# A change to a kernel

A Trainium2 kernel in raw Bass. Each change is traced through the code before it is run; then its result is given, and at the end why.

## The inputs

From the reference program:

~~~python
D_MODEL = 1024
BATCH = 1
SEQ = 1024
DEPTH = 1
D_RNN = 512
N_RNN_BLOCKS = 8
RNN_BLOCK = D_RNN // N_RNN_BLOCKS
CONV_WIDTH = 4
LRU_C = 8.0
N_HEADS = 8
HEAD_DIM = 64
D_ATTN = N_HEADS * HEAD_DIM
N_IDX_HEADS = 8
IDX_DIM = 64
MAX_TOPK = 256
Q_BLOCK = 128
D_MIX = D_RNN + D_ATTN
SPLITS = (D_RNN, D_RNN, D_ATTN, HEAD_DIM, HEAD_DIM, D_ATTN, N_IDX_HEADS * IDX_DIM, IDX_DIM, N_IDX_HEADS)
D_IN = sum(SPLITS)
EPS = 1e-6
kernel_name = "hymba_rglru_dsa_adaln_block"
_drawn_inputs = setup_inputs
def setup_inputs(seed: int = 0) -> dict:
    key = jax.random.key(seed)
    ks = jax.random.split(key, 16)
    f32 = jnp.float32
    x = jax.random.normal(ks[0], (BATCH, SEQ, D_MODEL), f32)
    c = jax.random.normal(ks[1], (BATCH, D_MODEL), f32)
    norm_g = 1.0 + 0.02 * jax.random.normal(ks[2], (DEPTH, D_MODEL), f32)
    ada_w = jax.random.normal(ks[3], (DEPTH, D_MODEL, 3 * D_MODEL), f32) * (0.5 * D_MODEL ** -0.5)
    ada_b = 0.02 * jax.random.normal(ks[4], (DEPTH, 3 * D_MODEL), f32)
    w_in = jax.random.normal(ks[5], (DEPTH, D_MODEL, D_IN), f32) * (D_MODEL ** -0.5)
    conv_w = jax.random.normal(ks[6], (DEPTH, CONV_WIDTH, D_RNN), f32) * (CONV_WIDTH ** -0.5)
    conv_b = 0.02 * jax.random.normal(ks[7], (DEPTH, D_RNN), f32)
    lru_wx = jax.random.normal(ks[8], (DEPTH, N_RNN_BLOCKS, RNN_BLOCK, RNN_BLOCK), f32) * (RNN_BLOCK ** -0.5)
    lru_bx = 0.02 * jax.random.normal(ks[9], (DEPTH, D_RNN), f32)
    lru_wa = jax.random.normal(ks[10], (DEPTH, N_RNN_BLOCKS, RNN_BLOCK, RNN_BLOCK), f32) * (RNN_BLOCK ** -0.5)
    lru_ba = 0.02 * jax.random.normal(ks[11], (DEPTH, D_RNN), f32)
    a_c = jax.random.uniform(ks[12], (DEPTH, D_RNN), f32, 0.9, 0.999)
    a0 = a_c ** (1.0 / LRU_C)
    lru_a = jnp.log(a0) - jnp.log1p(-a0)
    w_out = jax.random.normal(ks[13], (DEPTH, D_MIX, D_MODEL), f32) * (D_MIX ** -0.5)
    final_g = 1.0 + 0.02 * jax.random.normal(ks[14], (D_MODEL,), f32)
    return {"x": x, "c": c, "norm_g": norm_g, "ada_w": ada_w, "ada_b": ada_b, "w_in": w_in,
            "conv_w": conv_w, "conv_b": conv_b, "lru_wx": lru_wx, "lru_bx": lru_bx,
            "lru_wa": lru_wa, "lru_ba": lru_ba, "lru_a": lru_a, "w_out": w_out, "final_g": final_g}
def setup_inputs(seed=0):
    import zlib
    import numpy as np
    out = dict(_drawn_inputs(seed))
    spreads = {}
    factors = {'norm_g': 8.0, 'conv_b': 3.405, 'lru_bx': 39.484, 'lru_ba': 41.867, 'final_g': 8.875}
    for name, (base, spread) in spreads.items():
        noise = np.random.default_rng([zlib.crc32(name.encode()), seed]).standard_normal(out[name].shape)
        drawn = base * np.exp(spread * noise) if base else spread * noise
        out[name] = __import__('jax').numpy.asarray(drawn.astype(out[name].dtype))
    for name, factor in factors.items():
        out[name] = (out[name] * factor).astype(out[name].dtype)
    return out
~~~

## The kernel

This version passes the check below. Parts that the changes do not touch are left out, as marked.

~~~python
from contextlib import ExitStack
import concourse.bass as bass
from concourse import mybir
F32 = mybir.dt.float32
F32R = mybir.dt.float32r
BF16 = mybir.dt.bfloat16
I32 = mybir.dt.int32
P = 128
S = 1024
D = 1024
KC = D // P
NT = S // P
HALF = 512
HD = 64
NH = 8
D_RNN = 512
CT = D_RNN // P
CONV = 4
LRU_C = 8.0
TOPK = 256
EPS = 1e-6
BIG = 3.0e38
MOD_GROUPS = [(0, 3), (3, KC)]
SEARCH_BITS = 31
UNROLL = 5
COL = dict(xr=0, gr=512, q=1024, kv=1536, ga=1664, qi=2176, kiwi=2688)
D_IN = 2760
TILES = [("kiwi", 0, 72)] + [("qi", p, P) for p in range(4)]
for _ct in range(CT):
    TILES += [("xr", _ct, P), ("gr", _ct, P)]
TILES += [("ga", _ct, P) for _ct in range(3)]
TILES += [("kv", 0, P), ("gate", 0, P)] + [("q", p, P) for p in range(4)] + [("ga", 3, P)]
NJ = len(TILES)
J = {(kind, n): j for j, (kind, n, _) in enumerate(TILES)}
SLAB = {}
for _j, (_kind, _n, _w) in enumerate(TILES):
    if _kind != "gate":
        SLAB[_j] = len(SLAB)
SLAB_TILE = {w: j for j, w in SLAB.items()}
NW = len(SLAB)
PICK = [2, 7, 6, 5, 4, 3]
EARLY = 2
ACT_COLS = (1, 2, 3)
EARLY_UNIT = 17
SEARCHES_PER_TILE = 4
UNITS = [(i, h) for a, b in ((7, 2), (6, 3), (5, 4)) for h in range(NH) for i in (a, b)]
def keys_of(i):
    return (i + 1) * P
SCORE_OFF = {i: sum(keys_of(t) for t in range(2, i)) for i in range(2, NT)}
BIAS_OFF = {i: sum(keys_of(t) for t in range(i)) for i in range(NT)}
RAW_KINDS = ("kiwi", "qi", "ga", "kv", "q")
RAW_USE = [j for j, t in enumerate(TILES) if t[0] in RAW_KINDS]
HALVES = [j for j in RAW_USE if TILES[j][0] != "ga"]
QS = [j for j in RAW_USE if TILES[j][0] in ("qi", "q")]
ATT = [1, 0, 7, 6, 5, 4, 3, 2]
LAG_T = 1
LAG_PV = LAG_T + 2
LAG_O = LAG_T + 3
LAG_Y = LAG_T + 10
LAG_OUT = LAG_T + 12
LAST_STEP = 64 + LAG_OUT
MASK_STEPS = {2 * n + 1: PICK.index(i) for n, i in enumerate(ATT[2:])}
OUT_START = 17
PIECES = {g: [2 * (g - OUT_START), 2 * (g - OUT_START) + 1] for g in range(OUT_START, 2 * OUT_START - LAG_OUT)}
PIECES.update({g: [g - LAG_OUT] for g in range(2 * OUT_START - LAG_OUT, LAST_STEP)})
LATE_TILE = J["ga", 2]
def overlap_order():
    order = []
    ks = [(j, k) for j in range(J["xr", 0], LATE_TILE) for k in range(KC)]
    due = []
    done = 0
    for u in range(len(UNITS)):
        upto = min(len(ks), LEAD + (len(ks) - LEAD) * (u + 1) // (len(UNITS) - LAG))
        while done < upto:
            j, k = ks[done]
            kind, ct, _ = TILES[j]
            order.append(("kstep", j, k))
            done += 1
            if k == KC - 1 and kind == "xr":
                due += [(u + t // 2, "conv", ct, t) for t in range(CONV)]
            if k == KC - 1 and kind == "gr":
# ... lines 82 to 85 left out
        order.append(("idx", u))
    return order + [d[1:] for d in due]
RNN_STEPS = (5, 6, 7)
LAG = 0
LEAD = 8
OVERLAP = overlap_order()
SLOT = {}
# ... lines 93 to 98 left out
def pt_ring():
    uses = {}
    for g in range(LAST_STEP + 1):
        if g >= LAG_Y and (g - LAG_Y) % 8 == 0 and (g - LAG_Y) // 8 < NT:
            uses["Y", (g - LAG_Y) // 8, 0] = len(uses)
        if LAG_T <= g < 64 + LAG_T:
            i = ATT[(g - LAG_T) // 8]
            for b in range((keys_of(i) + HALF - 1) // HALF):
                uses["T", g - LAG_T, b] = len(uses)
    return uses
PT_USE = pt_ring()
def use_t(use):
    return sum(what == "T" and u < use for (what, n, b), u in PT_USE.items())
def last_t(g):
    return max(u for (what, n, b), u in PT_USE.items() if what == "T" and n == g)
PT_BY_USE = {u: key for key, u in PT_USE.items()}
def layer_kernel(nc, x, small, ada_w, ada_b, w_tiles, lru_wx, lru_wa, w_out, final_g, out):
    ALU = mybir.AluOpType
    ACT = mybir.ActivationFunctionType
    X = mybir.AxisListType.X
    with ExitStack() as ctx:
        def sem(name):
            return ctx.enter_context(nc.semaphore(name))
# ... lines 122 to 124 left out
        def region(size):
            at = free[0]
            free[0] += size
            assert free[0] <= end, (free[0], end)
            return at
        def sb(name, at, shape, dt=F32):
            t = nc.alloc_sbuf_tensor_at(name, shape, dt, offset=at)
            return t
        R_H = region(65536)
        ada = [sb(f"ada{k}", R_H + 8192 * k, [P, 2048]) for k in range(KC)]
# ... lines 135 to 139 left out
        R_W = region(24576)
# ... lines 141 to 147 left out
        R_Q = region(32768)
# ... lines 149 to 151 left out
        R_K = region(8192)
        key_hi = sb("key_hi", R_K, [P, S], F32R)
        key_lo = sb("key_lo", R_K + 4096, [P, S], F32R)
        R_V = region(4096)
        lru_w = sb("lru_w", R_V, [P, 2, CT, P])
        v_pair = sb("v_pair", R_V, [P, NT, P], F32R)
        R_S = region(4 * sum(keys_of(i) for i in range(2, NT)))
# ... lines 159 to 163 left out
        R_B = region(2 * sum(keys_of(i) for i in range(NT)))
# ... lines 165 to 168 left out
        R_R = region(12288)
# ... lines 170 to 185 left out
        R_YR = region(16384)
        R_GA = region(16384)
        xt = sb("xt", R_YR, [P, KC, S])
        yr = sb("yr", R_YR, [P, CT, S])
        yr_lo = sb("yr_lo", R_YR, [P, CT, S], F32R)
        ga = sb("ga", R_GA, [P, 4, S])
        R_G = region(4096)
        rnn = {}
# ... lines 194 to 207 left out
        def tiny(n, dt=F32):
            used[0] += n
            assert used[0] <= 224
            t = tinies[:, used[0] - n:used[0]]
            return t if dt == F32 else t.bitcast(dt)
        c_act = tiny(KC)
        ss = tiny(NT)
# ... lines 215 to 220 left out
        poly = tiny(12)
        lim = cst[:, 0:6]
        neg_thr = poly[:, 0:6]
        w_idx = tiny(NT * NH)
        nK = tiny(6)
        cnt = tiny(6)
        thr = tiny(6)
        cand = tiny(6)
        sign = tiny(6)
        pick = tiny(6)
        bit = tiny(6, I32)
        negmax = tiny(3)
        rsum = tiny(NH * 2)
        rinv = tiny(2)
        ssq = tiny(4)
        psum = [ctx.enter_context(nc.psum_tensor(f"bank{b}", [P, HALF], F32)) for b in range(8)]
# ... lines 237 to 290 left out
        counted_e = sem("counted_e")
        cand_a = sem("cand_a")
        cand_b = sem("cand_b")
        count_a = sem("count_a")
        count_b = sem("count_b")
        counted = sem("counted")
        narrowed = sem("narrowed")
        thr_ok = sem("thr_ok")
        compared = sem("compared")
# ... lines 300 to 332 left out
        def bank(b, w=HALF):
            return psum[b][:, 0:w]
        def prob_of(g):
            return (prob[0], prob[1], prob_late if g >= 16 else prob_early)[g % 3]
        def f32(ap):
            return ap.bitcast(F32)
        block = ctx.enter_context(nc.Block())
        @block.sync
        def _(sp):
            def load_slab(w):
                kind, n, width = TILES[SLAB_TILE[w]]
                c0 = COL[kind] + n * P
                if w >= 2:
                    sp.wait_ge(w_split, w - 1)
                src = w_tiles[:, KC * c0:KC * (c0 + width)].rearrange("p (k c) -> p k c", k=KC)
                sp.dma_start(w_raw[w % 2][:, :, 0:width], src).then_inc(w_in_s[w % 2], 16)
# ... lines 349 to 362 left out
            for j in range(NJ):
# ... lines 364 to 373 left out
                if kind in ("qi", "q"):
                    sp.wait_ge(halves_ok, halves)
                    e, o = 2 * n, 2 * n + 1
                    for dst, src in ((qs[0:64, e, :], half_hi[0:64, :]), (qs[64:128, e, :], half_lo[0:64, :]),
                                     (qs[64:128, o, :], half_hi[64:128, :]), (qs[0:64, o, :], half_lo[64:128, :])):
                        sp.dma_start(f32(dst), f32(src)).then_inc(stacked, 16)
                if kind == "ga" and n == 1:
                    sp.wait_ge(slot_done, len(SLOT))
                    sp.dma_start(ada_g[:, :, :], ada_w[:, 2 * D:3 * D].rearrange("(k p) n -> p k n", p=P)
# ... lines 383 to 409 left out
        def _(pool):
            chained = [0]
            def link(ins):
                chained[0] += 1
                ins.then_inc(pool_c, 1)
                pool.wait_ge(pool_c, chained[0])
# ... lines 416 to 426 left out
            def split_slab(w):
                pool.wait_ge(w_in_s[w % 2], 16 * (w // 2 + 1))
                width = TILES[SLAB_TILE[w]][2]
                if w >= 2:
                    pool.wait_ge(proj_done, SLAB_TILE[w - 2] + 1)
                src, hi, lo = (t[w % 2][:, :, 0:width] for t in (w_raw, w_hi, w_lo))
                link(nc.gpsimd.tensor_scalar(hi, src, 1.0, None, ALU.mult))
                nc.gpsimd.tensor_tensor(lo, src, f32(hi), ALU.subtract).then_inc(w_split, 1)
            def causal(i):
                d = score_sb[:, SCORE_OFF[i] + i * P:SCORE_OFF[i] + keys_of(i)]
                nc.gpsimd.affine_select(out=d, in_=d, compare_op=ALU.is_ge, fill=-BIG, base=0,
                                        pattern=[[-1, P]], channel_multiplier=1).then_inc(masked, 1)
            split_slab(0)
            split_slab(1)
            stacks = 0
            for j in range(NJ):
# ... lines 443 to 449 left out
                if kind == "gr":
# ... lines 451 to 454 left out
                    nc.gpsimd.tensor_tensor(gr, gr, tg, ALU.mult).then_inc(rnn_pool, 1)
                if (kind, n) in [("xr", ct) for ct in range(1, CT)] + [("ga", 0)]:
                    ct = J[kind, n] // 2 - J["xr", 0] // 2 - 1
                    th, sq = rnn["th"][:, :], rnn["s"][:, :]
# ... lines 459 to 464 left out
                    nc.gpsimd.tensor_tensor(yr[:, ct, :], yr[:, ct, :], rnn["gr"][:, :], ALU.mult).then_inc(rnn_done, 1)
                if (kind, n) == ("ga", 0):
                    pool.wait_ge(summed, len(UNITS))
                    for i in PICK[EARLY:]:
                        causal(i)
                    for i in (0, 1):
                        b = bias_sb[:, BIAS_OFF[i]:BIAS_OFF[i] + keys_of(i)]
                        link(nc.gpsimd.memset(b, 0.0))
                        nc.gpsimd.affine_select(out=b, in_=b, compare_op=ALU.is_ge, fill=BIG, base=i * P,
                                                pattern=[[-1, keys_of(i)]], channel_multiplier=1).then_inc(bias01_ok, 1)
                if kind in RAW_KINDS:
# ... lines 476 to 483 left out
                if kind in ("qi", "q"):
# ... lines 485 to 489 left out
                    nc.gpsimd.tensor_tensor(half_lo[:, :], raw[:, :], f32(half_hi[:, :]), ALU.subtract).then_inc(halves_ok, 1)
                if kind == "ga":
                    link(nc.gpsimd.tensor_scalar(raw[:, :], raw[:, :], 0.5, 0.5, ALU.mult, ALU.add))
                    nc.gpsimd.tensor_tensor(ga[:, n, :], ga[:, n, :], raw[:, :], ALU.mult).then_inc(ga_ok, 1)
                if kind == "gate":
                    pool.wait_ge(evac_done, j + 1)
# ... lines 496 to 500 left out
            def split_yr(ti):
                i = ATT[ti]
                pool.wait_ge(yr_hi_ok, ti + 1)
                t = slice(i * P, (i + 1) * P)
                nc.gpsimd.tensor_tensor(yr_lo[:, :, t], yr[:, :, t], f32(yr_hi[ti % 2][:, :, :]), ALU.subtract).then_inc(yr_ok, 1)
# ... lines 506 to 519 left out
        def _(act):
# ... lines 521 to 533 left out
            for k in range(KC):
                act.wait_ge(h_full, k + 1)
                nc.scalar.activation(h_hi[:, k, :], xt[:, k, :], ACT.Copy).then_inc(h_hi_ok, 1)
            def evacuate(j, parts=(0, 1)):
                kind, n, width = TILES[j]
                act.wait_ge(proj_done, j + 1)
                b0, b1 = proj_ps[j % 2]
                if kind in RAW_KINDS:
                    r = RAW_USE.index(j)
                    if r:
                        last = RAW_USE[r - 1]
                        if TILES[last][0] == "ga":
                            act.wait_ge(ga_ok, TILES[last][1] + 1)
                        else:
                            act.wait_ge(halves_ok, HALVES.index(last) + 1)
                    if kind == "qi" and n == 0:
                        act.wait_ge(wi_ps, 1)
                    if kind == "q" and n == 0:
                        act.wait_ge(v_ps, 1)
                        act.wait_ge(gate_ok, 1)
                if kind == "xr" and n:
                    act.wait_ge(conv_ok, CONV * n)
                    act.wait_ge(rnn_pool, 4 * n - 2)
                if kind == "gr" and n:
                    act.wait_ge(rnn_done, n)
                if kind in ("ga", "gate") and n == 0:
                    act.wait_ge(rnn_done, CT)
                if kind == "kv":
                    act.wait_ge(slot_done, len(SLOT))
                if kind in ("qi", "q") and QS.index(j):
                    act.wait_ge(stacked, 64 * QS.index(j))
                dst, off = {"xr": (xp, CONV - 1), "gr": (rnn["gr"], 0), "gate": (gate_bc, 0)}.get(kind, (raw, 0))
                for part in parts:
                    src = psum[(b0, b1)[part]]
                    t = slice(part * HALF, (part + 1) * HALF)
                    if kind == "kv":
                        nc.scalar.activation(key_hi[0:64, t], src[0:64, :], ACT.Copy, scale=-1.0)
                        nc.scalar.activation(raw[0:64, t], src[0:64, :], ACT.Copy, scale=-1.0)
                        ins = nc.scalar.activation(raw[64:128, t], src[64:128, :], ACT.Copy)
                    elif kind == "ga":
                        nc.scalar.activation(ga[:, n, t], src[:, :], ACT.Copy)
                        ins = nc.scalar.activation(raw[:, t], src[:, :], ACT.Tanh, scale=0.5)
                    else:
                        if kind == "kiwi":
                            nc.scalar.activation(key_hi[0:64, t], src[0:64, :], ACT.Copy)
                        if kind in ("qi", "q"):
                            nc.scalar.activation(half_hi[:, t], src[:, :], ACT.Copy)
                        ins = nc.scalar.activation(dst[0:width, off + part * HALF:off + (part + 1) * HALF], src[0:width, :], ACT.Copy)
                if parts[-1] == 1:
                    ins.then_inc(evac_done, 1)
            evacuate(0)
            act.wait_ge(wi_ps, 1)
            nc.scalar.activation(w_idx[:, :], psum[4][:, 0:NT * NH], ACT.Copy, scale=NH ** -0.5).then_inc(wi_ok, 1)
            for j in range(1, J["xr", 0]):
                evacuate(j)
            def take_sign(c):
                i = PICK[c]
                sc = score_sb[:, SCORE_OFF[i]:SCORE_OFF[i] + keys_of(i)]
                act.wait_ge(sign_ok, 1 if c < EARLY else 2)
                nc.scalar.activation(sc, sc, ACT.Copy, scale=sign[:, c:c + 1]).then_inc(signed, 1)
            def sum_signs(c, to):
                i = PICK[c]
                return nc.scalar.activation(to, score_sb[:, SCORE_OFF[i]:SCORE_OFF[i] + keys_of(i)], ACT.Sign,
                                            bias=cand[:, c:c + 1], scale=-1.0, accum_out=cnt[:, c:c + 1])
            def early_search(e):
                act.wait_ge(cand_e, e + 1)
                if e == 0:
                    act.wait_ge(signed, 1)
                sum_signs(1, junk_early[PICK[1]]).then_inc(count_e, 1)
            relus = 0
            for o in OVERLAP:
                if o[0] == "kstep" and o[2] == KC - 1 and TILES[o[1]][0] != "ga":
                    evacuate(o[1])
                if o[0] == "idx":
                    i, h = UNITS[o[1]]
                    slot = SLOT[o]
                    n = keys_of(i)
                    act.wait_ge(slot_done, slot + 1)
                    if relus >= 2:
                        act.wait_ge(summed, relus - 1)
                    dst = relu_sb[relus % 2]
                    for c in range(0, n, HALF):
                        w = min(HALF, n - c)
                        ins = nc.scalar.activation(dst[:, c:c + w], psum[4 + 2 * (slot % 2) + c // HALF][:, 0:w], ACT.Relu, scale=HD ** -0.5)
                    ins.then_inc(slot_free, 1)
                    relus += 1
                    if o[1] == EARLY_UNIT + 1:
                        take_sign(1)
                    if o[1] > EARLY_UNIT:
                        early_search(o[1] - EARLY_UNIT - 1)
                if o[0] == "gates":
                    ct = o[1]
                    if ct == 0:
                        act.wait_ge(stacked, 16 * 16)
                    else:
                        act.wait_ge(rnn_pool, 4 * ct)
                    for g in (0, 1):
                        slot = SLOT[o + (g,)]
                        act.wait_ge(slot_done, slot + 1)
                        dst = rnn["gx"] if g == 0 else rnn["a"]
                        for c in range(2):
                            ins = nc.scalar.activation(dst[:, c * HALF:(c + 1) * HALF], bank(4 + 2 * (slot % 2) + c), ACT.Sigmoid,
                                                       bias=sm[:, 52 + 4 * g + ct:53 + 4 * g + ct])
                        ins.then_inc(slot_free, 1)
                if o[0] == "silu":
                    act.wait_ge(conv_ok, CONV * (o[1] + 1))
                    nc.scalar.activation(tg, rnn["gr"][:, :], ACT.Sigmoid).then_inc(act_rnn, 1)
                if o[0] == "decay":
                    ct = o[1]
                    act.wait_ge(slot_free, SLOT["gates", ct, 1] + 1)
                    if ct:
                        act.wait_ge(rnn_dve, 3 * ct)
                    nc.scalar.activation(rnn["th"][:, :], rnn["a"][:, :], ACT.Tanh, scale=cst[:, 12 + ct:13 + ct]).then_inc(act_rnn, 1)
                    act.wait_ge(act_rnn, 4 * ct + 2)
                    nc.scalar.activation(rnn["a"][:, :], rnn["a"][:, :], ACT.Exp, scale=cst[:, 8 + ct:9 + ct]).then_inc(act_rnn, 1)
                if o[0] == "root":
                    nc.scalar.activation(rnn["s"][:, :], rnn["th"][:, :], ACT.Sqrt).then_inc(act_rnn, 1)
            for e in range(len(UNITS) - EARLY_UNIT - 1, SEARCH_BITS):
                early_search(e)
            def search(n):
                act.wait_ge(cand_a, n + 1)
                sum_signs(2, junk[PICK[2]]).then_inc(count_a, 1)
                act.wait_ge(cand_b, n + 1)
                sum_signs(3, junk[PICK[3]]).then_inc(count_b, 1)
            searches = 0
            for j in range(J["gr", CT - 1] + 1, NJ):
                if j < LATE_TILE - 1:
                    evacuate(j)
                    continue
                if j == LATE_TILE - 1:
                    take_sign(2)
                    take_sign(3)
                    act.wait_ge(signed, 3)
                for n in range(SEARCHES_PER_TILE if j >= LATE_TILE else 1):
                    if searches < SEARCH_BITS:
                        search(searches)
                        searches += 1
                    if n == 0 and TILES[j][:2] == ("q", 0):
                        act.wait_ge(v_ps, 1)
                        nc.scalar.activation(v_raw[:, :, :], psum[6][:, :].rearrange("p (c d) -> p c d", d=HD), ACT.Copy)
                        nc.scalar.activation(v_pair[:, :, 0:HD], psum[6][:, :].rearrange("p (c d) -> p c d", d=HD), ACT.Copy).then_inc(v_evac, 1)
                    if n == SEARCHES_PER_TILE - 2 or j == LATE_TILE - 1:
                        evacuate(j, (0,))
                evacuate(j, (1,))
            for n in range(searches, SEARCH_BITS):
                search(n)
            def compare(place):
                c = MASK_STEPS[sorted(MASK_STEPS)[place]]
                i = PICK[c]
                n = keys_of(i)
                t = bias_sb[:, BIAS_OFF[i]:BIAS_OFF[i] + n]
                nc.scalar.activation(t, score_sb[:, SCORE_OFF[i]:SCORE_OFF[i] + n], ACT.Sign, bias=neg_thr[:, c:c + 1],
                                     scale=sign[:, c:c + 1]).then_inc(compared, 1)
                act.wait_ge(compared, place + 1)
                nc.scalar.activation(above[i][:, :], t, ACT.Relu, accum_out=cnt[:, c:c + 1]).then_inc(above_ok, 1)
            act.wait_ge(thr_ok, 2)
            compare(0)
            def yr_half(ti):
                i = ATT[ti]
                if ti >= 2:
                    act.wait_ge(out_ps, 2 * (ti - 1))
                nc.scalar.activation(yr_hi[ti % 2][:, :, :], yr[:, :, i * P:(i + 1) * P], ACT.Copy).then_inc(yr_hi_ok, 1)
            masks = 0
            for g in range(LAST_STEP + 1):
                if g >= LAG_Y and (g - LAG_Y) % 8 == 0 and (g - LAG_Y) // 8 < NT:
# ... lines 699 to 744 left out
                for o in PIECES.get(g, ()):
# ... lines 746 to 748 left out
                    act.wait_ge(x1_ok, 2 * ti + half + 1)
                    if ti and not half:
                        act.wait_ge(rstd1_ok, ti)
                    if ti + half:
# ... lines 753 to 759 left out
        def _(dve):
            chained = [0]
            def link(ins):
                chained[0] += 1
                ins.then_inc(dve_c, 1)
                dve.wait_ge(dve_c, chained[0])
            dve.wait_ge(small_in, 16)
            link(nc.vector.tensor_scalar(cst[:, 16:20], sm[:, 60:64], -1.0, None, ALU.mult))
            nc.vector.tensor_tensor(cst[:, 16:20], sm[:, 60:64], cst[:, 16:20], ALU.max).then_inc(cst_ok, 1)
            dve.wait_ge(tanh_c, 1)
            link(nc.vector.scalar_tensor_tensor(c_act[:, :], c_act[:, :], 1.0, sm[:, 0:8], ALU.add, ALU.mult))
            nc.vector.tensor_scalar(c_act[:, :], c_act[:, :], 0.5, None, ALU.mult).then_inc(c_ok, 1)
            dve.wait_ge(exp_a, 1)
            e, s1, s2 = poly[:, 0:4], poly[:, 4:8], poly[:, 8:12]
            link(nc.vector.tensor_scalar(s1, e, 2.0, None, ALU.add))
            link(nc.vector.reciprocal(s1, s1))
            link(nc.vector.tensor_tensor(s1, s1, e, ALU.mult))
            link(nc.vector.tensor_tensor(s2, s1, s1, ALU.mult))
            link(nc.vector.tensor_scalar(e, s2, 1.0 / 19, None, ALU.mult))
            for n in (17, 15, 13, 11, 9, 7, 5, 3):
                link(nc.vector.scalar_tensor_tensor(e, e, 1.0 / n, s2, ALU.add, ALU.mult))
            link(nc.vector.scalar_tensor_tensor(e, e, 1.0, s1, ALU.add, ALU.mult))
            link(nc.vector.tensor_scalar(s1, sm[:, 60:64], -1.0, 0.0, ALU.mult, ALU.max))
            link(nc.vector.scalar_tensor_tensor(s1, e, 2.0, s1, ALU.mult, ALU.add))
            nc.vector.tensor_scalar(cst[:, 8:12], s1, -LRU_C, None, ALU.mult)
            nc.vector.tensor_scalar(cst[:, 12:16], s1, LRU_C / 2, None, ALU.mult).then_inc(cst_ok, 1)
            dve.wait_ge(ident_ok, 1)
            nc.vector.tensor_tensor(fold[:, :], ident[:, 0:HD], ident[:, HD:P], ALU.add).then_inc(consts_ok, 1)
            for t in range(NT):
                dve.wait_ge(rstd_ok, t + 1)
                nc.vector.tensor_scalar(x_sb[:, t, :], x_sb[:, t, :], rstd[:, t:t + 1], None, ALU.mult).then_inc(xn_ok, 1)
            for k in range(KC):
                dve.wait_ge(ada_in[k], 16)
                for n, (g0, g1) in enumerate(MOD_GROUPS):
                    v_acc, v_ada = (t[:, :].rearrange("p (b m) -> p b m", b=2)[:, :, g0 * P:g1 * P] for t in (acc, ada[k]))
                    if k == 0:
                        dve.wait_ge(c_ok, 1)
                        nc.vector.tensor_scalar(v_acc, v_ada, c_act[:, k:k + 1], None, ALU.mult).then_inc(acc_ok, 1)
                    else:
                        dve.wait_ge(acc_ok, len(MOD_GROUPS) * (k - 1) + n + 1)
                        nc.vector.scalar_tensor_tensor(v_acc, v_ada, c_act[:, k:k + 1], v_acc, ALU.mult, ALU.add).then_inc(acc_ok, 1)
            dve.wait_ge(xt_act, 2 * KC)
            for k in range(KC):
                for n, (g0, g1) in enumerate(MOD_GROUPS):
                    if k == g0:
                        dve.wait_ge(mod_ps, n + 1)
                        v_mod, v_ps, v_b = (t.rearrange("p (b k) -> p b k", b=2)[:, :, g0:g1] for t in (mod[:, :], psum[7 - n][:, 0:16], sm[:, 16:32]))
                        link(nc.vector.tensor_tensor(v_mod, v_ps, v_b, ALU.add))
                        link(nc.vector.scalar_tensor_tensor(mod[:, 8 + g0:8 + g1], mod[:, 8 + g0:8 + g1], 1.0, sm[:, 8 + g0:8 + g1], ALU.add, ALU.mult))
                nc.vector.tensor_scalar(xt[:, k, :], xt[:, k, :], mod[:, 8 + k:9 + k], mod[:, k:k + 1], ALU.mult, ALU.add).then_inc(h_full, 1)
                if k:
                    dve.wait_ge(h_hi_ok, k)
                    nc.vector.tensor_tensor(h_lo[:, k - 1, :], xt[:, k - 1, :], f32(h_hi[:, k - 1, :]), ALU.subtract).then_inc(h_lo_ok, 1)
            dve.wait_ge(h_hi_ok, KC)
            nc.vector.tensor_tensor(h_lo[:, KC - 1, :], xt[:, KC - 1, :], f32(h_hi[:, KC - 1, :]), ALU.subtract).then_inc(h_lo_ok, 1)
            dve.wait_ge(h_lo_ok, KC)
            nc.vector.memset(xp[:, 0:CONV - 1], 0.0)
            def cols(c, t):
                return t[:, c:c + 1]
            def scores(c):
                return score_sb[:, SCORE_OFF[PICK[c]]:SCORE_OFF[PICK[c]] + keys_of(PICK[c])]
            def prepare(a, b, to):
                dve.wait_ge(masked, b)
                for c in range(a, b):
                    ins = nc.vector.tensor_scalar(to[PICK[c]], scores(c), 0.0, -float(TOPK), ALU.is_ge, ALU.add, accum_out=cols(c, cnt))
                link(ins)
                link(nc.vector.tensor_scalar(pick[:, a:b], cnt[:, a:b], 0.0, None, ALU.is_ge))
                nc.vector.tensor_scalar(sign[:, a:b], pick[:, a:b], 2.0, -1.0, ALU.mult, ALU.add).then_inc(sign_ok, 1)
                for c in range(a, b):
                    n = keys_of(PICK[c])
                    ins = nc.vector.tensor_scalar(cols(c, nK), cols(c, pick), float(n - 2 * TOPK + 1), -float(n - TOPK + 1), ALU.mult, ALU.add)
                link(ins)
                for c in range(a, b):
                    if c in ACT_COLS:
                        nc.vector.tensor_scalar(cols(c, lim), cols(c, nK), 2.0, float(keys_of(PICK[c])), ALU.mult, ALU.add)
                nc.vector.memset(thr[:, a:b], 0.0)
                if a:
                    nc.vector.memset(bit[:, :], 1 << 30)
                nc.vector.memset(cand[:, a:b].bitcast(I32), 1 << 30).then_inc(cand_a if a else cand_e, 1)
                dve.wait_ge(sign_ok, 2 if a else 1)
                for c in range(a, b):
                    if c not in ACT_COLS:
                        ins = nc.vector.tensor_scalar(scores(c), scores(c), cols(c, sign), None, ALU.mult)
                if a:
                    ins.then_inc(cand_b, 1)
                    dve.wait_ge(cand_b, 1)
                else:
                    link(ins)
            def early_count(e):
                nc.vector.tensor_scalar(junk_early[PICK[0]], scores(0), cols(0, cand), cols(0, nK), ALU.is_ge, ALU.add,
                                        accum_out=cols(0, cnt)).then_inc(counted_e, 1)
            def early_update(e):
                dve.wait_ge(counted_e, e + 1)
                nc.vector.scalar_tensor_tensor(cols(0, cand), cols(0, cnt), 0.0, cols(0, cand), ALU.is_ge, ALU.mult)
                dve.wait_ge(count_e, e + 1)
                link(nc.vector.scalar_tensor_tensor(cols(1, cand), cols(1, cnt), cols(1, lim), cols(1, cand), ALU.is_le, ALU.mult))
                link(nc.vector.tensor_tensor(thr[:, 0:EARLY], thr[:, 0:EARLY], cand[:, 0:EARLY], ALU.max))
                if e < SEARCH_BITS - 1:
                    nc.vector.tensor_scalar(cand[:, 0:EARLY].bitcast(I32), thr[:, 0:EARLY].bitcast(I32), 1 << (SEARCH_BITS - 2 - e),
                                            None, ALU.bitwise_or).then_inc(cand_e, 1)
                    dve.wait_ge(cand_e, e + 2)
            dve.wait_ge(wi_ok, 1)
            sums = 0
            for o in OVERLAP:
                if o[0] == "conv":
                    ct, t = o[1:]
                    xc = rnn["xc"][:, :]
                    if t == 0:
                        dve.wait_ge(evac_done, J["xr", ct] + 1)
                        if ct:
                            dve.wait_ge(rnn_pool, 4 * ct - 3)
                        nc.vector.tensor_scalar(xc, xp[:, CONV - 1:CONV - 1 + S], sm[:, 35 + 4 * ct:36 + 4 * ct], sm[:, 48 + ct:49 + ct],
                                                ALU.mult, ALU.add).then_inc(conv_ok, 1)
                    else:
                        dve.wait_ge(conv_ok, CONV * ct + t)
                        nc.vector.scalar_tensor_tensor(xc, xp[:, t - 1:t - 1 + S], sm[:, 31 + 4 * ct + t:32 + 4 * ct + t], xc,
                                                       ALU.mult, ALU.add).then_inc(conv_ok, 1)
                if o[0] == "idx":
                    i, h = UNITS[o[1]]
                    n = keys_of(i)
                    e = o[1] - EARLY_UNIT - 1
                    if e == -1:
                        prepare(0, EARLY, junk_early)
                    if e > 0:
                        early_update(e - 1)
                    if e >= 0:
                        early_count(e)
                    dve.wait_ge(slot_free, SLOT[o] + 1)
                    dst = score_sb[:, SCORE_OFF[i]:SCORE_OFF[i] + n]
                    w = w_idx[:, i * NH + h:i * NH + h + 1]
                    src = relu_sb[sums % 2][:, 0:n]
                    if h == 0:
                        nc.vector.tensor_scalar(dst, src, w, 0.0, ALU.mult, ALU.add).then_inc(summed, 1)
                    else:
                        dve.wait_ge(summed, sums - 1)
                        nc.vector.scalar_tensor_tensor(dst, src, w, dst, ALU.mult, ALU.add).then_inc(summed, 1)
                    sums += 1
                if o[0] == "rnn":
                    ct, step = o[1:]
                    th, a, sq = (rnn[name][:, :] for name in ("th", "a", "s"))
                    if step == 0:
                        dve.wait_ge(act_rnn, 4 * ct + 4)
                        nc.vector.scalar_tensor_tensor(th, a, 1.0, th, ALU.add, ALU.mult).then_inc(rnn_dve, 1)
                    if step == 1:
                        nc.vector.scalar_tensor_tensor(sq, a, 1.0, sq, ALU.add, ALU.mult).then_inc(rnn_dve, 1)
                    if step == 2:
                        dve.wait_ge(rnn_pool, 4 * ct + 4)
                        nc.vector.tensor_tensor_scan(yr[:, ct, :], th, sq, 0.0, ALU.mult, ALU.add).then_inc(rnn_dve, 1)
            for e in range(len(UNITS) - EARLY_UNIT - 1, SEARCH_BITS):
                early_update(e - 1)
                early_count(e)
            early_update(SEARCH_BITS - 1)
            prepare(EARLY, len(PICK), junk)
            def search(it):
                first = ACT_COLS[-1] + 1
                def count(c):
                    nc.vector.tensor_scalar(junk[PICK[c]], scores(c), cols(c, cand), cols(c, nK), ALU.is_ge, ALU.add,
                                            accum_out=cols(c, cnt)).then_inc(counted, 1)
                nc.vector.tensor_scalar(bit[:, :], bit[:, :], 1, None, ALU.logical_shift_right).then_inc(narrowed, 1)
                count(first)
                dve.wait_ge(count_a, it + 1)
                nc.vector.scalar_tensor_tensor(cols(2, cand), cols(2, cnt), cols(2, lim), cols(2, cand), ALU.is_le, ALU.mult).then_inc(narrowed, 1)
                count(first + 1)
                dve.wait_ge(narrowed, it * 6 + 2)
                nc.vector.tensor_tensor(cols(2, thr), cols(2, thr), cols(2, cand), ALU.max).then_inc(narrowed, 1)
                dve.wait_ge(count_b, it + 1)
                nc.vector.scalar_tensor_tensor(cols(3, cand), cols(3, cnt), cols(3, lim), cols(3, cand), ALU.is_le, ALU.mult).then_inc(narrowed, 1)
                dve.wait_ge(narrowed, it * 6 + 3)
                nc.vector.tensor_tensor(cols(2, cand).bitcast(I32), cols(2, thr).bitcast(I32), cols(2, bit), ALU.bitwise_or).then_inc(cand_a, 1)
                dve.wait_ge(counted, it * 2 + 2)
                nc.vector.scalar_tensor_tensor(cand[:, first:], cnt[:, first:], 0.0, cand[:, first:], ALU.is_ge, ALU.mult).then_inc(narrowed, 1)
                dve.wait_ge(narrowed, it * 6 + 5)
                nc.vector.tensor_tensor(thr[:, 3:], thr[:, 3:], cand[:, 3:], ALU.max).then_inc(narrowed, 1)
                dve.wait_ge(narrowed, it * 6 + 6)
                nc.vector.tensor_tensor(cand[:, 3:].bitcast(I32), thr[:, 3:].bitcast(I32), bit[:, 3:], ALU.bitwise_or).then_inc(cand_b, 1)
                dve.wait_ge(cand_b, it + 2)
            search(0)
            with nc.vector.Fori(0, (SEARCH_BITS - 1) // UNROLL) as turn:
                for u in range(UNROLL):
                    search(turn * UNROLL + (u + 1))
            low, high, carry = (poly[:, 3 * n:3 * n + 3].bitcast(I32) for n in range(3))
            act_cols = slice(ACT_COLS[0], ACT_COLS[-1] + 1)
            found = thr[:, act_cols].bitcast(I32)
            nc.vector.tensor_scalar(low, found, 0xFFFF, None, ALU.bitwise_and)
            link(nc.vector.tensor_scalar(high, found, 16, None, ALU.logical_shift_right))
            link(nc.vector.tensor_scalar(low, low, 1, None, ALU.add))
            link(nc.vector.tensor_scalar(carry, low, 16, None, ALU.logical_shift_right))
            nc.vector.tensor_scalar(low, low, 0xFFFF, None, ALU.bitwise_and)
            link(nc.vector.tensor_tensor(high, high, carry, ALU.add))
            link(nc.vector.tensor_scalar(high, high, 16, None, ALU.logical_shift_left))
            link(nc.vector.tensor_tensor(cand[:, act_cols].bitcast(I32), high, low, ALU.bitwise_or))
            for c in ACT_COLS:
                ins = nc.vector.tensor_scalar(junk[PICK[c]], scores(c), cols(c, cand), cols(c, nK),
                                              ALU.is_ge, ALU.add, accum_out=cols(c, cnt))
            link(ins)
            link(nc.vector.scalar_tensor_tensor(cand[:, act_cols], cnt[:, act_cols], 0.0, cand[:, act_cols], ALU.is_ge, ALU.mult))
            nc.vector.tensor_tensor(thr[:, act_cols], thr[:, act_cols], cand[:, act_cols], ALU.max).then_inc(thr_ok, 1)
            dve.wait_ge(thr_ok, 1)
            nc.vector.scalar_tensor_tensor(neg_thr, thr[:, :], -1.0, sign[:, :], ALU.mult, ALU.mult).then_inc(thr_ok, 1)
            def mask(c, place):
                i = PICK[c]
                n = keys_of(i)
                t = bias_sb[:, BIAS_OFF[i]:BIAS_OFF[i] + n]
                dve.wait_ge(compared, place + 1)
                nc.vector.tensor_scalar(tie[i][:, :], t, 0.0, None, ALU.is_equal)
                dve.wait_ge(above_ok, place + 1)
                link(nc.vector.tensor_scalar(cols(c, nK), cols(c, cnt), -1.0, float(TOPK), ALU.mult, ALU.add))
                link(nc.vector.tensor_tensor_scan(rank[:, 0:n], tie[i][:, :], tie[i][:, :], 0.0, ALU.add, ALU.max))
                link(nc.vector.scalar_tensor_tensor(tie[i][:, :], rank[:, 0:n], cols(c, nK), tie[i][:, :], ALU.is_le, ALU.mult))
                nc.vector.tensor_tensor(t, above[i][:, :], tie[i][:, :], ALU.add).then_inc(chosen, 1)
            dve.wait_ge(ga_ok, 4)
            dve.wait_ge(bias01_ok, 2)
            for g in range(LAST_STEP + 1):
                if g < 64:
                    i = ATT[g // 8]
                    n = keys_of(i)
                    if g == 16:
                        dve.wait_ge(bias_ok, len(PICK))
# ... lines 978 to 998 left out
                if g % 2 == 1 and g < 16:
                    m = g // 2
                    dve.wait_ge(wo_scaled, m + 1)
                    nc.vector.tensor_scalar(wo_hi[:, m, :], wo_raw[:, m, :], 1.0, None, ALU.mult).then_inc(wo_hi_ok, 1)
                if g in MASK_STEPS:
                    mask(MASK_STEPS[g], g // 2)
# ... lines 1005 to 1013 left out
                if g >= LAG_Y and (g - LAG_Y) % 8 == 0 and (g - LAG_Y) // 8 < NT:
# ... lines 1015 to 1023 left out
                    nc.vector.tensor_tensor(ya_raw[ti % 2][:, :, :], psum[use % 2][:, :].rearrange("p (c q) -> p c q", q=P),
                                            ga[:, :, i * P:(i + 1) * P], ALU.mult).then_inc(ya_mul, 1)
                    dve.wait_ge(ya_hi_ok, ti + 1)
                    nc.vector.tensor_tensor(ya_lo[ti % 2][:, :, :], ya_raw[ti % 2][:, :, :], f32(ya_hi[ti % 2][:, :, :]), ALU.subtract).then_inc(ya_ok, 1)
# ... lines 1028 to 1036 left out
                if g >= LAG_O and (g - LAG_O) % 2 == 0 and (g - LAG_O) // 2 < 32:
# ... lines 1038 to 1048 left out
                    nc.vector.tensor_tensor(o_sb[:, pr * P:(pr + 1) * P].rearrange("p (h d) -> p h d", h=2),
                                            psum[2][:, c0:c0 + P].rearrange("p (h d) -> p h d", h=2),
                                            rinv[:, :].unsqueeze(2).to_broadcast([P, 2, HD]), ALU.mult).then_inc(o_ok, 1)
            dve.wait_ge(rstd1_ok, NT)
            dve.wait_ge(fg_in, 16)
# ... lines 1054 to 1058 left out
        def _(pe):
# ... lines 1060 to 1075 left out
            def kstep(j, k):
# ... lines 1077 to 1088 left out
                if kind == "gate":
                    for half in range(2):
                        ins = nc.tensor.matmul(bank(banks[half]), c_act[:, k:k + 1].to_broadcast([P, P]), ada_g[:, k, half * HALF:(half + 1) * HALF],
                                               start=(k == 0), stop=(k == KC - 1))
                else:
# ... lines 1094 to 1157 left out
            def wait_pt_free(use):
                what, n, _ = PT_BY_USE[use - 2]
                if what == "T":
                    pe.wait_ge(t_lo, use_t(use - 2) + 1)
                else:
                    pe.wait_ge(ya_mul, n + 1)
# ... lines 1164 to 1244 left out
def kernel(**inputs):
# ... lines 1246 to 1248 left out
    a = {k: np.asarray(v) for k, v in inputs.items()}
    def cols(v):
        return v.reshape(-1, P).T
    w3 = a["w_in"][0].reshape(KC, P, D_IN).transpose(1, 0, 2)
    spans = sorted({COL[kind] + n * P for kind, n, _ in TILES if kind != "gate"} | {D_IN})
    tiles = [w3[:, :, c0:c1].reshape(P, -1) for c0, c1 in zip(spans[:-1], spans[1:])]
    conv = a["conv_w"][0].reshape(CONV, CT, P).transpose(2, 1, 0).reshape(P, CT * CONV)
    small = [cols(a["c"][0]), cols(a["norm_g"][0]), cols(a["ada_b"][0][:2 * D]), conv, cols(a["conv_b"][0]),
             cols(a["lru_bx"][0]), cols(a["lru_ba"][0]), cols(a["lru_a"][0])]
    arrays = {
        "x": a["x"][0], "small": np.concatenate(small, axis=1), "ada_w": a["ada_w"][0], "ada_b": a["ada_b"][0],
# ... lines 1260 to 1264 left out
    args = [nc.dram_tensor(f"in_{k}", v.shape, mybir.dt.from_np(v.dtype), kind="ExternalInput").ap() for k, v in arrays.items()]
    out = nc.dram_tensor("out", (S, D), F32, kind="ExternalOutput").ap()
    layer_kernel(nc, *args, out)
    r = run_bass_kernel_spmd(nc, [{f"in_{k}": v for k, v in arrays.items()}], core_ids=[0])
    return r.results[0]["out"].reshape(1, S, D)
~~~

## The check

Each version is built for the chip and then run in the instruction-level simulator with its race detector on. The run must end, and the outputs must be finite and agree with the reference within bounds. A version can fail by a data race, a semaphore race, a deadlock, NaN or inf, wrong values, a read of memory that it has not written, or a refusal by the build. The simulator fills memory that was never written with NaN and refuses most reads of bytes that still belong to an earlier tile.

## Change 1, to the kernel above

~~~diff
--- before.py
+++ after.py
@@ -41,6 +41,7 @@
 PICK = [2, 7, 6, 5, 4, 3]
 EARLY = 2
 ACT_COLS = (1, 2, 3)
+EVAC_UNIT = 47
 EARLY_UNIT = 17
 SEARCHES_PER_TILE = 4
 UNITS = [(i, h) for a, b in ((7, 2), (6, 3), (5, 4)) for h in range(NH) for i in (a, b)]
@@ -621,6 +622,8 @@
                         take_sign(1)
                     if o[1] > EARLY_UNIT:
                         early_search(o[1] - EARLY_UNIT - 1)
+                    if o[1] == EVAC_UNIT:
+                        evacuate(J["ga", 0])
                 if o[0] == "gates":
                     ct = o[1]
                     if ct == 0:
@@ -658,7 +661,6 @@
             searches = 0
             for j in range(J["gr", CT - 1] + 1, NJ):
                 if j < LATE_TILE - 1:
-                    evacuate(j)
                     continue
                 if j == LATE_TILE - 1:
                     take_sign(2)
@@ -834,7 +836,8 @@
                         nc.vector.tensor_scalar(cols(c, lim), cols(c, nK), 2.0, float(keys_of(PICK[c])), ALU.mult, ALU.add)
                 nc.vector.memset(thr[:, a:b], 0.0)
                 if a:
-                    nc.vector.memset(bit[:, :], 1 << 30)
+                    nc.vector.memset(bit[:, 0:1], 1 << 30)
+                    nc.vector.memset(bit[:, 1:2], 1 << 29)
                 nc.vector.memset(cand[:, a:b].bitcast(I32), 1 << 30).then_inc(cand_a if a else cand_e, 1)
                 dve.wait_ge(sign_ok, 2 if a else 1)
                 for c in range(a, b):
@@ -910,33 +913,35 @@
                 early_count(e)
             early_update(SEARCH_BITS - 1)
             prepare(EARLY, len(PICK), junk)
+            bits = bit[:, 0:2]
+            drop = bit[:, 2:6]
+            def as_bits(a, b):
+                return cand[:, a:b].bitcast(I32)
             def search(it):
                 first = ACT_COLS[-1] + 1
                 def count(c):
                     nc.vector.tensor_scalar(junk[PICK[c]], scores(c), cols(c, cand), cols(c, nK), ALU.is_ge, ALU.add,
                                             accum_out=cols(c, cnt)).then_inc(counted, 1)
-                nc.vector.tensor_scalar(bit[:, :], bit[:, :], 1, None, ALU.logical_shift_right).then_inc(narrowed, 1)
                 count(first)
                 dve.wait_ge(count_a, it + 1)
-                nc.vector.scalar_tensor_tensor(cols(2, cand), cols(2, cnt), cols(2, lim), cols(2, cand), ALU.is_le, ALU.mult).then_inc(narrowed, 1)
+                nc.vector.scalar_tensor_tensor(drop[:, 0:1], cols(2, cnt), cols(2, lim), bits[:, 0:1], ALU.is_gt, ALU.mult).then_inc(narrowed, 1)
                 count(first + 1)
-                dve.wait_ge(narrowed, it * 6 + 2)
-                nc.vector.tensor_tensor(cols(2, thr), cols(2, thr), cols(2, cand), ALU.max).then_inc(narrowed, 1)
+                dve.wait_ge(narrowed, it * 4 + 1)
+                nc.vector.scalar_tensor_tensor(as_bits(2, 3), drop[:, 0:1], bits[:, 1:2], as_bits(2, 3), ALU.bitwise_or, ALU.bitwise_xor).then_inc(cand_a, 1)
                 dve.wait_ge(count_b, it + 1)
-                nc.vector.scalar_tensor_tensor(cols(3, cand), cols(3, cnt), cols(3, lim), cols(3, cand), ALU.is_le, ALU.mult).then_inc(narrowed, 1)
-                dve.wait_ge(narrowed, it * 6 + 3)
-                nc.vector.tensor_tensor(cols(2, cand).bitcast(I32), cols(2, thr).bitcast(I32), cols(2, bit), ALU.bitwise_or).then_inc(cand_a, 1)
+                nc.vector.scalar_tensor_tensor(drop[:, 1:2], cols(3, cnt), cols(3, lim), bits[:, 0:1], ALU.is_gt, ALU.mult).then_inc(narrowed, 1)
                 dve.wait_ge(counted, it * 2 + 2)
-                nc.vector.scalar_tensor_tensor(cand[:, first:], cnt[:, first:], 0.0, cand[:, first:], ALU.is_ge, ALU.mult).then_inc(narrowed, 1)
-                dve.wait_ge(narrowed, it * 6 + 5)
-                nc.vector.tensor_tensor(thr[:, 3:], thr[:, 3:], cand[:, 3:], ALU.max).then_inc(narrowed, 1)
-                dve.wait_ge(narrowed, it * 6 + 6)
-                nc.vector.tensor_tensor(cand[:, 3:].bitcast(I32), thr[:, 3:].bitcast(I32), bit[:, 3:], ALU.bitwise_or).then_inc(cand_b, 1)
+                nc.vector.scalar_tensor_tensor(drop[:, 2:4], cnt[:, first:], 0.0, bits[:, 0:1].to_broadcast([P, 2]), ALU.is_lt, ALU.mult).then_inc(narrowed, 1)
+                dve.wait_ge(narrowed, it * 4 + 3)
+                nc.vector.scalar_tensor_tensor(as_bits(3, 6), drop[:, 1:4], bits[:, 1:2], as_bits(3, 6), ALU.bitwise_or, ALU.bitwise_xor).then_inc(cand_b, 1)
                 dve.wait_ge(cand_b, it + 2)
+                nc.vector.tensor_scalar(bits, bits, 1, None, ALU.logical_shift_right).then_inc(narrowed, 1)
             search(0)
             with nc.vector.Fori(0, (SEARCH_BITS - 1) // UNROLL) as turn:
                 for u in range(UNROLL):
                     search(turn * UNROLL + (u + 1))
+            nc.vector.tensor_copy(thr[:, 3:], cand[:, 3:])
+            link(nc.vector.tensor_copy(cols(2, thr), cols(2, cand)))
             low, high, carry = (poly[:, 3 * n:3 * n + 3].bitcast(I32) for n in range(3))
             act_cols = slice(ACT_COLS[0], ACT_COLS[-1] + 1)
             found = thr[:, act_cols].bitcast(I32)
~~~

### Trace

1. The hunks in order.
- `EVAC_UNIT = 47` is a new constant.
- In ACT's overlap loop, unit 47 now also runs `evacuate(J["ga", 0])`: proj_ps, `ga`, `raw`, evac_done.
- In the later ACT loop, the `evacuate(j)` for `j < LATE_TILE - 1` is removed.
- In `prepare`, `bit` gets 1<<30 in column 0 and 1<<29 in column 1.
- In `search`, `bits = bit[:, 0:2]` and `drop = bit[:, 2:6]` replace the thr/cand chain. narrowed goes from 6 to 4 increments per search, and the shift moves from the head to the tail.
- After the loop, two copies move `cand` columns 2 to 5 into `thr`.

2. Is ga0 still evacuated exactly once? Tile numbers are kiwi 0, qi 1–4, xr/gr 5–12, ga0 13, ga1 14, ga2 15. `LATE_TILE` is 15, so `j < 14` held only for j = 13. The removed call is the one that was moved, and evac_done still reaches 14 after 13. UNITS has 48 entries, so unit 47 exists and is the last.

3. Can the moved call hang? It waits `proj_done >= 14`, `halves_ok >= 5` (last raw user is qi3) and `rnn_done >= CT`. There are 80 ksteps (j from 5 to 14). At unit u, `upto = 8 + 72*(u+1)//48`. Tile gr3 needs 64, reached at u = 37; ga0 needs 72, reached at u = 42; all 80 are out at u = 47. So the projection precedes the wait.

4. rnn_done 4 needs ACT's own `decay` and `root` for ct 3. If those came after unit 47 on ACT, ACT would wait for itself. Their due offsets are in the left-out lines of overlap_order. With gr3 finishing at u = 37 and `RNN_STEPS = (5, 6, 7)`, the printed numbers are compatible with u = 42 to 44, but the offsets are not printed in full, so no fault can be established. DVE's unit 47 runs `early_update(28)`, needing count_e 29; ACT issues `early_search(29)` before the inserted call, so that side is not held.

5. Does the early write of `ga` and `raw` meet another tile? Their neighbours in R_GA and R_R are partly unprinted. `raw` was last read for qi3, closed by halves_ok 5; the rnn scratch is guarded by rnn_done 4. What remains cannot be decided from the printed lines.

6. Is the new search arithmetic right? In trip 0, `bits` is (2^30, 2^29) and cand is 2^30. `drop` is 2^30 when the count fails, else 0. Powers of two are exact in fp32, so the int32 output is exact. `(drop | 2^29) ^ cand` gives 2^29 on failure and 2^30+2^29 on success, as before. In trip 15 bits is (2^15, 2^14). In trip 30 bits is (1, 0), so the xor only removes a failed last bit, and cand is the final threshold. `is_gt` negates `is_le`, and `is_lt` negates `is_ge`. The values agree.

7. Are the operands legal? The xor instructions have int32 tensors and an int32 pointer scalar `bits[:, 1:2]`. The Trainium skill's page on DVE scalar operands says a 4-byte pointer scalar reaches the lane as raw bits in bit-vector mode. `drop[:, 2:4]` takes a broadcast of one column, an ordinary read step of 0. No refusal is visible.

8. Do the narrowed counts fit? One search increments at drop 0, drop 1, drop 2:4 and the shift: 4. Trip `it` starts from 4·it issued increments. `narrowed >= it*4 + 1` is met by drop 0, and `it*4 + 3` by drop 2:4. For it = 0 these are 1 and 3; for it = 30, 121 and 123. All increments are DVE's own in queue order, so no wait is met by a wrong increment.

9. Who orders the shift before its readers? Trip `it` ends:
`dve.wait_ge(cand_b, it + 2)`
`nc.vector.tensor_scalar(bits, bits, 1, None, ALU.logical_shift_right).then_inc(narrowed, 1)`.
Trip it+1 begins with `count(first)`, then `dve.wait_ge(count_a, it + 1)` with its new index, then drop 0, which reads `bits[:, 0:1]`. For trip 0 the reader is safe: the memsets precede cand_b 1, which `prepare` awaits.

10. In trip 1, the shift of trip 0 raises narrowed to 4. The first wait reaching 4 is `narrowed >= 5`, after drop 0 has already read. Can count_a 2 stand in? ACT's second `search` needs cand_a 2, raised by trip 0's column-2 xor, which was issued before the shift. cand_b 2 is also raised before the shift. So both counts can be complete with the shift unfinished, and neither carries its completion.

11. Does the queue close it? VectorE is a FIFO, but the Trainium skill's VectorE page warns that the drain does not make a same-engine read-after-write safe and that a semaphore is needed. It also reports that one intervening DVE operation removed the staleness in measurement; `count(first)` is such an operation. That is an observation of values, not a semaphore order. Elsewhere the kernel waits even with operations between: `dve.wait_ge(summed, sums - 1)` covers a write two units back, and the old search awaited narrowed after `count(first + 1)`. The old shift at the head was covered by `narrowed >= it*6 + 3` before `bit` was read. The moved shift lost its covering wait.

12. The other dependencies of the search: drop 0 to the column-2 xor is closed by `it*4 + 1`; drops 1 and 2:4 to the other xor by `it*4 + 3`; the xors' reads of `bits` before the shift by cand_b. In later trips `bits[:, 1:2]` is read after `narrowed >= it*4 + 1`, which includes the prior shift. Only drop 0's read of `bits[:, 0:1]` is open, and it recurs in trips 1 to 30.

13. The copies: cand 3 to 5 are closed by cand_b 32. Column 2 was written before that increment in the same FIFO. The first copy is followed by the linked second, whose completion covers it before `found` is read.

14. Weighing: the arithmetic and counts hold, and the moved evacuation leaves a possible hang that the printed lines do not show. The certain defect is the unordered write of `bits` by the shift and the read by the next trip's drop 0, same bytes, on every schedule. The forecast is a data race reported in the second search, with finite and probably right values underneath.

Verdict before the run: it fails with a data race (chance of passing: 14 in 100).

### Result

The version failed with a data race.

~~~text
RaceCondition: Single-core race (core 0)
READ(tinies_136) without proper synchronization with prior op WRITE(tinies_136) which is DVE instruction #334, but this READ is only synchronized with DVE instructions through #333.
Prior Instruction I-2658 : DVE TensorScalarPtr wait:S[cand_b]>=2 out=[dt.int32@tinies_136_set+175:[[224, 128], [1, 2]]] in=[dt.int32@tinies_136_set+175:[[224, 128], [1, 2]], 1] op0=AluOpType.logical_shift_right reverse0=False op1=AluOpType.bypass reverse1=False apply_transpose=False is_tensor_scalar_addr=False is_scalar_tensor_tensor=False is_tensor_tensor_scan=False negate_second_output=False  update:S[narrowed]++1
Current Instruction I-2670 : DVE TensorScalarPtr wait:S[count_a]>=R[DVE_tmp_2667] out=[dt.int32@tinies_136_set+177:[[224, 128], [1, 1]]] in=[dt.float32@tinies_136_set+147:[[224, 128], [1, 1]], dt.float32@tinies_136_set+45:[[224, 128], [1, 1]], dt.int32@tinies_136_set+175:[[224, 128], [1, 1]]] op0=AluOpType.is_gt reverse0=False op1=AluOpType.mult reverse1=False apply_transpose=False is_tensor_scalar_addr=False is_scalar_tensor_tensor=True is_tensor_tensor_scan=False negate_second_output=False  update:S[narrowed]++1
~~~

## Trying a fix

Steps 9 to 12 found it: the prior write I-2658, DVE instruction #334, is trip 0's shift of `bits`; I-2670 is trip 1's drop 0, synchronized only through #333. A repair here can be a wait counting the shift's narrowed increment; the tail of `search` serves every trip.

~~~diff
--- before.py
+++ after.py
@@ -937,4 +937,5 @@
                 dve.wait_ge(cand_b, it + 2)
                 nc.vector.tensor_scalar(bits, bits, 1, None, ALU.logical_shift_right).then_inc(narrowed, 1)
+                dve.wait_ge(narrowed, it * 4 + 4)
             search(0)
             with nc.vector.Fori(0, (SEARCH_BITS - 1) // UNROLL) as turn:
~~~

Trip `it` issues its fourth narrowed increment at the shift, so `it * 4 + 4` is reachable and completes the shift before the next trip reads `bits`; the last value is 124. DVE waits only on its own issued work, so no new cycle arises. I-2670's wait on count_a suggests ACT had already passed the moved evacuation, which weakens the feared hang. Later readers of `ga` in unprinted lines remain a small risk. Chance of passing: 88 in 100.

The patched version passed the check.

The pass confirms that waiting for all four narrowed increments completes the shift before the next trip reads `bits`, and that the moved evacuation does not hang in the simulator; the patched version was not run on a chip. The patch cures the fault and keeps the whole change. It gives up the chance for `count(first)`, which does not read `bits`, to start before the shift completes; a wait just before drop 0 would have kept it.

## Why change 1 failed

The rule, from the message and the Trainium skill's VectorE page, is that on VectorE queue order and the automatic drain after each op do not secure a same-engine read-after-write; a wait or an explicit drain must carry the writer's completion. Before the change the shift led the trip, and `narrowed >= it*6 + 2` already counted it before `bit` was read. That page also measured one intervening DVE operation removing staleness, and `count(first)` intervenes, so harm on a chip is unsettled.

The trace in hindsight. The forecast before the first run was right. Step 10 decided it, with step 9 naming the pair. Step 4 rested on left-out lines of overlap_order and step 5 on unprinted placements. The patched version keeps the moved evacuation, so its pass settles both doubts for the simulator, along with steps 6 to 8 on values, operands and counts and step 13 on the copies.

To carry over. When an update moves from the head of a loop body to its tail, find the wait that carries its completion before the next trip's first read. A wait on another engine's count does not carry it if that count depends only on earlier instructions.
